# A change to a kernel

A Trainium2 kernel in Tile. Each change is traced through the code before it is run; then its result is given, and at the end why.

## The inputs

From the reference program:

~~~python
D_MODEL = 1024
BATCH = 1
SEQ = 1024
DEPTH = 1
N_RET_HEADS = 4
RET_QK_DIM = 128
RET_V_DIM = 2 * RET_QK_DIM
RET_QK_W = N_RET_HEADS * RET_QK_DIM
RET_V_W = N_RET_HEADS * RET_V_DIM
CHUNK = 128
ROPE_BASE = 10000.0
POOL_WINDOWS = (2, 4, 8, 16)
POOL_GROUPS = len(POOL_WINDOWS)
POOL_GROUP_DIM = 128
POOL_W = POOL_GROUPS * POOL_GROUP_DIM
D_FF = 4 * D_MODEL
IN_COLS = 2 * RET_QK_W + 2 * RET_V_W + POOL_W + 2 * D_MODEL
EPS = 1e-6
kernel_name = "hybrid_retention_pool_gated_block"
_drawn_inputs = setup_inputs
def setup_inputs(seed: int = 0) -> dict:
    key = jax.random.key(seed)
    ks = jax.random.split(key, 16)
    L = DEPTH
    f32 = jnp.float32
    def nrm(k, shape, fan_in):
        return jax.random.normal(k, shape, f32) * (fan_in ** -0.5)
    def gain(k, shape):
        return 1.0 + 0.02 * jax.random.normal(k, shape, f32)
    return {
        "x": jax.random.normal(ks[0], (BATCH, SEQ, D_MODEL), f32),
        "ln_mix": gain(ks[1], (L, D_MODEL)),
        "w_in": nrm(ks[2], (L, D_MODEL, IN_COLS), D_MODEL),
        "b_gate": 0.02 * jax.random.normal(ks[3], (L, 2 * D_MODEL), f32),
        "gn_gain": gain(ks[4], (L, RET_V_W)),
        "w_ret_up": nrm(ks[5], (L, RET_V_W, D_MODEL), RET_V_W),
        "pool_w": nrm(ks[6], (L, POOL_GROUPS, POOL_GROUP_DIM, POOL_GROUP_DIM), POOL_GROUP_DIM),
        "pool_scale": gain(ks[7], (L, POOL_W)),
        "w_pool_up": nrm(ks[8], (L, POOL_W, D_MODEL), POOL_W),
        "w_o": nrm(ks[9], (L, D_MODEL, D_MODEL), D_MODEL),
        "ln_mlp": gain(ks[10], (L, D_MODEL)),
        "w_up": nrm(ks[11], (L, D_MODEL, D_FF), D_MODEL),
        "w_down": nrm(ks[12], (L, D_FF, D_MODEL), D_FF),
        "ln_final": gain(ks[13], (D_MODEL,)),
    }
def setup_inputs(seed=0):
    import zlib
    import numpy as np
    out = dict(_drawn_inputs(seed))
    spreads = {}
    factors = {'ln_mix': 3.295,
     'b_gate': 8.0,
     'gn_gain': 30.74,
     'pool_scale': 23.947,
     'ln_mlp': 12.996,
     'ln_final': 7.477}
    for name, (base, spread) in spreads.items():
        noise = np.random.default_rng([zlib.crc32(name.encode()), seed]).standard_normal(out[name].shape)
        drawn = base * np.exp(spread * noise) if base else spread * noise
        out[name] = __import__('jax').numpy.asarray(drawn.astype(out[name].dtype))
    for name, factor in factors.items():
        out[name] = (out[name] * factor).astype(out[name].dtype)
    return out
~~~

## The kernel

This version passes the check below.

~~~python
from contextlib import ExitStack
import numpy as np
import concourse.bass as bass
import concourse.tile as tile
from concourse import mybir
from concourse._compat import with_exitstack
from concourse.masks import make_identity
F32 = mybir.dt.float32
F32R = mybir.dt.float32r
AF = mybir.ActivationFunctionType
ALU = mybir.AluOpType
PSUM = bass.MemoryType.PSUM
P = 128
D = 1024
S = 1024
KT = D // P
TT = S // P
HALF = 512
NH = 4
DK = 128
DV = 256
CH = 128
WINDOWS = (2, 4, 8, 16)
DFF = 4096
NF = DFF // P
NJ = NF // 2
NLAST = 4
EPS = 1e-6
GAMMA = [1.0 - 2.0 ** (-5.0 - h) for h in range(NH)]
V_LNM, V_GNG, V_BG, V_PSC, V_LNL, V_LNF, V_N = 0, 8, 16, 32, 36, 44, 52
@with_exitstack
def block_kernel(ctx: ExitStack, tc: tile.TileContext, a: dict, out: bass.AP):
    nc = tc.nc
    ctx.enter_context(nc.allow_low_precision("float32 operands are carried as exact pairs"))
    consts = ctx.enter_context(tc.tile_pool(name="consts", bufs=1))
    apool = ctx.enter_context(tc.tile_pool(name="apool", bufs=1))
    wpool = ctx.enter_context(tc.tile_pool(name="wpool", bufs=4))
    rpool = ctx.enter_context(tc.tile_pool(name="rpool", bufs=2))
    stat = ctx.enter_context(tc.tile_pool(name="stat", bufs=2))
    pmm = ctx.enter_context(tc.tile_pool(name="pmm", bufs=5, space=PSUM))
    paux = ctx.enter_context(tc.tile_pool(name="paux", bufs=3, space=PSUM))
    nc.scalar.preload_act_table_set("sigmoid_and_others")
    idle = apool.tile([P, HALF], mybir.dt.bfloat16, tag="a", name="idle", bufs=5)
    nc.vector.memset(idle, 0.0)
    awake = pmm.tile([P, HALF], F32, tag="mm", name="awake")
    for i in range(12):
        nc.tensor.matmul(awake, idle[:, :P], idle, start=True, stop=True)
    ident = consts.tile([P, P], F32, name="ident")
    make_identity(nc, ident)
    ones = consts.tile([P, 2], F32, name="ones")
    nc.gpsimd.memset(ones, 1.0)
    nhalf = consts.tile([P, 4], F32, name="nhalf")
    nc.gpsimd.memset(nhalf, -0.5)
    vec = consts.tile([P, V_N], F32, name="vec")
    decays = consts.tile([P, 3, NH], F32, name="decays")
    mask = consts.tile([P, NH, CH], F32, tag="mask", name="mask")
    corr = consts.tile([P, 4, 16], F32, name="corr")
    BUFS = {"h": 16, "r": 16, "a": 5, "e": 4}
    def a_tile(tag, name, dtype=F32, shape=(P, S)):
        return apool.tile(list(shape), dtype, tag=tag, name=name, bufs=BUFS[tag])
    def pair_tile(tag, name):
        return a_tile(tag, name, F32R, (P, 2, HALF))
    def mm_bank(name):
        return pmm.tile([P, HALF], F32, tag="mm", name=name)
    def aux_bank(name):
        return paux.tile([P, HALF], F32, tag="aux", name=name)
    def w_tile(name, dtype=F32R):
        return wpool.tile([P, 2 * S], dtype, tag="w", name=name)
    def load_raw(src, name):
        raw = rpool.tile([P, S], F32, tag="raw", name=f"raw_{name}")
        nc.sync.dma_start(raw, src)
        return raw
    def split_weights(raw, hi, lo, on_vector=False):
        if on_vector:
            nc.vector.tensor_copy(hi, raw)
        else:
            nc.scalar.activation(hi, raw, AF.Copy)
        nc.vector.tensor_tensor(lo, raw, hi.bitcast(F32), ALU.subtract)
    def load_split(src, hi, lo, name):
        split_weights(load_raw(src, name), hi, lo)
    def load_piece(src, name, cols=P, raw=None, on_vector=False):
        w = w_tile(name)
        raw = raw if raw is not None else load_raw(src, name)
        split_weights(raw, w[:, :S], w[:, S:], on_vector)
        return w.rearrange("p (s k j) -> p s k j", s=2, j=cols)
    def load_wide(src, name, raws=None):
        whi, wlo = w_tile(name + "_hi"), w_tile(name + "_lo")
        for i in range(2):
            sl = slice(i * S, (i + 1) * S)
            raw = raws[i] if raws else load_raw(src[i], f"{name}_{i}")
            split_weights(raw, whi[:, sl], wlo[:, sl])
        return [w.rearrange("p (k j) -> p k j", j=256) for w in (whi, wlo)]
    PASSES = ((0, 0), (0, 1), (1, 0))
    def product(ps, nk, stationary, moving, ks=None):
        for k in ks or range(nk):
            for i, (sa, sb) in enumerate(PASSES):
                nc.tensor.matmul(
                    ps, stationary(k, sa), moving(k, sb),
                    start=k == 0 and i == 0, stop=k == nk - 1 and i == len(PASSES) - 1,
                )
    def feature_major(ps, w, x, half, nk=KT, j0=0, ks=None):
        product(
            ps, nk,
            lambda k, s: w[:, s, k, j0 : j0 + P],
            lambda k, s: x[k][half][:, s, :],
            ks,
        )
    def split_pair(dst, src):
        nc.scalar.activation(dst[:, 0, :], src, AF.Copy)
        nc.vector.tensor_tensor(dst[:, 1, :], src, dst[:, 0, :].bitcast(F32), ALU.subtract)
    def split_scaled(dst, ps, scale):
        nc.scalar.activation(dst[:, 0, :], ps, AF.Copy, scale=scale)
        nc.vector.scalar_tensor_tensor(
            dst[:, 1, :], ps, scale, dst[:, 0, :].bitcast(F32), ALU.mult, ALU.subtract
        )
    def rstd_of(ssq, name, n):
        tag = f"rstd_{name}" if name[0] == "a" else "rstd"
        rstd = stat.tile([P, n], F32, tag=tag, name=f"rstd_{name}")
        if name[0] == "z":
            nc.scalar.activation(rstd, ssq, AF.Copy, scale=1.0 / D, bias=EPS)
        else:
            nc.vector.tensor_scalar(rstd, ssq, 1.0 / D, EPS, ALU.mult, ALU.add)
        nc.gpsimd.tensor_tensor(rstd, rstd, nhalf[:, :n], ALU.pow)
        return rstd
    def spread(rstd, n, name):
        ps = aux_bank(f"spread_{name}")
        for t in range(n):
            nc.tensor.transpose(
                ps[:, t * P : (t + 1) * P], rstd[:, t : t + 1].to_broadcast([P, P]), ident
            )
        return ps[:, : n * P]
    def token_rstd(sums, name):
        n = sums[0].shape[1] // P
        ps = aux_bank(f"sums_{name}")
        for t in range(n):
            for i, part in enumerate(sums):
                nc.tensor.matmul(
                    ps[:, t : t + 1], part[:, t * P : (t + 1) * P], ones[:, :1],
                    start=i == 0, stop=i == len(sums) - 1,
                )
        return spread(rstd_of(ps[:, :n], name, n), n, name)
    dram = ctx.enter_context(tc.tile_pool(name="dram", bufs=1, space=bass.MemoryType.DRAM))
    def dram_tile(name, shape):
        return dram.tile(list(shape), F32, name=name)
    B11, B21, B22, T1, T2, T3, T4 = range(7)
    class Unit:
        def __init__(self, name, src, tags="a"):
            self.name, self.ws, self.tags = name, {}, tags
            raw = w_tile(f"raw_{name}", F32)
            nc.sync.dma_start(raw, src)
            raw = raw.rearrange("p (b j) -> p b j", b=4)
            a11, a12, a22, a21 = (raw[:, i, :] for i in range(4))
            tmp = w_tile(f"tmp_{name}", F32).rearrange("p (b j) -> p b j", b=4)
            self.p1, self.u2, self.u4, s3 = (tmp[:, i, :] for i in range(4))
            s1, s2, s4 = a21, a11, a12
            self.made = {
                B11: (a11,),
                T2: (s2, (s3, a11, a21), (s1, a21, a22), (s2, s1, a11)),
                T1: (s1,), T3: (s3,), B21: (a12,), B22: (s4, (s4, a12, s2)), T4: (a22,),
            }
        def stationary(self, x):
            if x not in self.ws:
                src, *adds = self.made[x]
                for dst, u, v in adds:
                    nc.vector.tensor_tensor(dst, u, v, ALU.add)
                tag = self.tags[len(self.ws) % len(self.tags)]
                self.ws[x] = pair_tile(tag, f"w{x}_{self.name}")
                split_pair(self.ws[x], src)
            return self.ws[x]
        def begin(self, *xs):
            for x in xs:
                self.stationary(x)
            return self
    def seven(unit, moving, done, late=False, opened=None, after=None):
        name, p1, u2, u4 = unit.name, unit.p1, unit.u2, unit.u4
        def mult(ps, x, ks=range(4), start=True):
            w = unit.stationary(x)
            for k in ks:
                for n, (sa, sb) in enumerate(PASSES):
                    nc.tensor.matmul(
                        ps, w[:, sa, k * P : (k + 1) * P], moving[x][k][:, sb, :],
                        start=start and k == 0 and n == 0, stop=k == 3 and n == 2,
                        skip_group_check=not start,
                    )
        X, Y = mm_bank(f"ps_X{name}"), aux_bank(f"ps_Y{name}")
        Z, V = mm_bank(f"ps_Z{name}"), mm_bank(f"ps_V{name}")
        groups = {B11: X, T2: Y, T1: Z, T3: V}
        rest = range(4)
        if late:
            rest = (3,)
            for x, ps in groups.items():
                mult(ps, x, range(3))
        if opened:
            opened()
        mult(X, B11, rest)
        nc.scalar.activation(p1, X, AF.Copy)
        mult(Y, T2, rest)
        nc.vector.tensor_tensor(u2, p1, Y, ALU.subtract)
        mult(X, B21, start=False)
        done(0, 0, X)
        if after:
            after()
        mult(Z, T1, rest)
        nc.vector.tensor_tensor(u4, u2, Z, ALU.add)
        mult(V, T3, rest)
        done(1, 1, V, u4)
        mult(Z, B22, start=False)
        done(0, 1, Z, u2)
        mult(V, T4, start=False)
        done(1, 0, V, u2)
    def token_blocks(lo, hi):
        return lo[:, :HALF], lo[:, HALF:], hi[:, :HALF], hi[:, HALF:]
    xT = a["xT"].rearrange("(k p) t -> p k t", p=P)
    hT = [[None, None] for _ in range(KT)]
    nc.scalar.dma_start(vec, a["vec"])
    raw_q = rpool.tile([P, S], F32, tag="raw", name="raw_w_qT0")
    xt = [[None] * (KT // 2) for _ in range(2)]
    def load_xT(half, pairs=range(KT // 2)):
        for kp in pairs:
            xt[half][kp] = a_tile("r", f"xT{half}_{kp}", shape=(P, 2, HALF))
            nc.sync.dma_start(
                xt[half][kp], xT[:, 2 * kp : 2 * kp + 2, half * HALF : (half + 1) * HALF]
            )
    xs = []
    def load_x(half):
        for t in range(4 * half, 4 * half + 4):
            xs.append(a_tile("r", f"x_{t}"))
            nc.sync.dma_start(xs[t], a["x"][t * P : (t + 1) * P, :])
    xt[0][0] = a_tile("r", "xT0_0", shape=(P, 2, HALF))
    nc.sync.dma_start(raw_q[:, :HALF], a["w_fm"][0][:, :HALF])
    nc.scalar.dma_start(xt[0][0][:, 0, :], xT[:, 0, :HALF])
    nc.sync.dma_start(xt[0][0][:, 1, :], xT[:, 1, :HALF])
    load_xT(0, (1,))
    nc.sync.dma_start(raw_q[:, HALF:], a["w_fm"][0][:, HALF:])
    raw_k = load_raw(a["w_fm"][4], "w_kT0")
    load_xT(0, (2, 3))
    load_xT(1)
    R1 = a_tile("e", "R1")
    load_x(0)
    cosT, sinT = a_tile("r", "cosT"), a_tile("r", "sinT")
    nc.sync.dma_start(cosT, a["cosT"])
    nc.sync.dma_start(sinT, a["sinT"])
    raw_q1 = load_raw(a["w_fm"][1], "w_qT1")
    load_x(1)
    raw_v = [load_raw(a["w_v"][0][0], "w_v0_0")]
    raw_v.append(load_raw(a["w_v"][0][1], "w_v0_1"))
    for t, name in ((mask, "mask"), (decays, "decays"), (corr, "corr")):
        nc.sync.dma_start(t, a[name])
    def gained_half(half, ks=range(KT)):
        for k in ks:
            hT[k][half] = pair_tile("h", f"hT{k}_{half}")
            split_scaled(
                hT[k][half], xt[half][k // 2][:, k % 2, :], vec[:, V_LNM + k : V_LNM + k + 1]
            )
    w_q = w_tile("w_qT0").rearrange("p (s n) -> p s n", s=2)
    for sl in (slice(0, HALF), slice(HALF, S)):
        split_weights(raw_q[:, sl], w_q[:, 0, sl], w_q[:, 1, sl], on_vector=True)
        if sl.start == 0:
            gained_half(0, range(4))
    w_first = {"qT0": w_q.rearrange("p s (k j) -> p s k j", j=P)}
    w_first["kT0"] = load_piece(None, "w_kT0", raw=raw_k)
    gained_half(0, range(4, KT))
    gained_half(1)
    w_first["qT1"] = load_piece(None, "w_qT1", raw=raw_q1)
    rstd1 = []
    for half in range(2):
        sl = slice(half * HALF, (half + 1) * HALF)
        ssq = stat.tile([P, 4], F32, tag="ssq", name=f"ssq_a{half}")
        for t in range(4):
            xh = xs[half * 4 + t]
            nc.scalar.activation(xh, xh, AF.Square, accum_out=ssq[:, t : t + 1])
        rstd1.append(rstd_of(ssq, f"a{half}", 4))
        nc.vector.tensor_copy(R1[:, sl], spread(rstd1[half], 4, f"a{half}"))
        nc.vector.tensor_tensor(cosT[:, sl], cosT[:, sl], R1[:, sl], ALU.mult)
        nc.vector.tensor_tensor(sinT[:, sl], sinT[:, sl], R1[:, sl], ALU.mult)
    def rotary(*wanted):
        ws, dsts = {}, {}
        for col, name in wanted:
            w = w_first.pop(name, None)
            ws[name] = w if w is not None else load_piece(a["w_fm"][col], f"w_{name}")
            dsts[name] = a_tile("r", name)
        order = [(name, half) for half in range(2) for _, name in wanted]
        for name, half in order:
            dst = dsts[name]
            sl = slice(half * HALF, (half + 1) * HALF)
            ps = mm_bank(f"ps_{name}_{half}")
            feature_major(ps, ws[name], hT, half)
            tmp = a_tile("r", f"rot_{name}_{half}", shape=(P, HALF))
            nc.vector.tensor_tensor(dst[:, sl], ps, cosT[:, sl], ALU.mult)
            nc.vector.tensor_tensor(tmp[64:, :], ps[:64, :], sinT[:64, sl], ALU.mult)
            nc.vector.tensor_tensor(tmp[:64, :], ps[64:, :], sinT[64:, sl], ALU.mult)
            nc.vector.tensor_tensor(dst[:, sl], dst[:, sl], tmp, ALU.add)
        return [dsts[name] for _, name in wanted]
    def values(h):
        w = load_wide(a["w_v"][h], f"w_v{h}", raw_v if h == 0 else None)
        v = []
        for pr in range(TT // 2):
            vt = a_tile("r", f"v{h}_{pr}", F32R, (P, 2, 2, DV))
            ps = mm_bank(f"ps_v{h}_{pr}")
            half = pr // 2
            for i in range(2):
                c0 = (pr % 2 * 2 + i) * P
                product(
                    ps[:, i * DV : (i + 1) * DV], KT,
                    lambda k, s: hT[k][half][:, s, c0 : c0 + P],
                    lambda k, s: w[s][:, k, :],
                )
            for i in range(2):
                t = pr % 2 * 2 + i
                split_scaled(
                    vt[:, :, i, :], ps[:, i * DV : (i + 1) * DV], rstd1[half][:, t : t + 1]
                )
            v.append(vt)
        return v
    def exact(ps, lhs, rhs, start=True, stop=True):
        for n, (sa, sb) in enumerate(PASSES):
            nc.tensor.matmul(
                ps, lhs(sa), rhs(sb), start=start and n == 0, stop=stop and n == len(PASSES) - 1
            )
    retn_dram = dram_tile("retn_dram", (KT, P, S))
    def retain(h, qT, kT, v):
        kz, scm = [], []
        for half in range(2):
            ps = aux_bank(f"ps_kt{h}_{half}")
            for t in range(4):
                c = half * 4 + t
                nc.tensor.transpose(
                    ps[:, t * CH : (t + 1) * CH], kT[:, c * CH : (c + 1) * CH], ident
                )
            kz.append(pair_tile("r", f"kz{h}_{half}"))
            split_scaled(kz[half], ps, decays[:, 0, h : h + 1])
            ps = aux_bank(f"ps_s{h}_{half}")
            for t in range(4):
                c = half * 4 + t
                sl = slice(c * CH, (c + 1) * CH)
                nc.tensor.matmul(
                    ps[:, t * CH : (t + 1) * CH], kT[:, sl], qT[:, sl], start=True, stop=True
                )
            pc = ps.rearrange("p (c i) -> p c i", i=CH)
            nc.vector.tensor_tensor(
                pc, pc, mask[:, h : h + 1, :].to_broadcast([P, 4, CH]), ALU.mult
            )
            scm.append(pair_tile("r", f"scm{h}_{half}"))
            split_pair(scm[half], ps)
        def chunk(pairs, c):
            return lambda s: pairs[c // 4][:, s, c % 4 * CH : (c % 4 + 1) * CH]
        def v_of(c):
            return lambda s: v[c // 2][:, s, c % 2, :]
        qp = [pair_tile("r", f"qp{h}_{i}") for i in range(2)]
        for i in range(2):
            split_pair(qp[i], qT[:, i * HALF : (i + 1) * HALF])
        st = a_tile("r", f"st{h}", shape=(P, 4, DV))
        sp = []
        decay = float(GAMMA[h] ** CH)
        for pr in range(4):
            ps = aux_bank(f"ps_kv{h}_{pr}")
            sp.append(a_tile("r", f"sp{h}_{pr}", F32R, (P, 2, 2, DV)))
            for c in range(pr * 2, min(pr * 2 + 2, TT - 1)):
                i = c % 2
                pc = ps[:, i * DV : (i + 1) * DV]
                exact(pc, chunk(kz, c), v_of(c))
                new = st[:, c % 4, :]
                if c == 0:
                    nc.vector.tensor_copy(new, pc)
                else:
                    nc.vector.scalar_tensor_tensor(
                        new, st[:, (c - 1) % 4, :], decay, pc, ALU.mult, ALU.add
                    )
                split_pair(sp[pr][:, :, i, :], new)
        def st_of(c):
            return lambda s: sp[(c - 1) // 2][:, s, (c - 1) % 2, :]
        rn = []
        for half in range(2):
            rt = a_tile("a", f"rn{h}_{half}", shape=(P, 4, DV))
            bst = stat.tile([P, 4, 6], F32, tag="bst", name=f"bst{h}_{half}", bufs=2)
            mv = stat.tile([P, 4, 2], F32, tag="mv", name=f"mv{h}_{half}", bufs=2)
            rs = stat.tile([P, 4], F32, tag="rs", name=f"rs{h}_{half}", bufs=2)
            for pr in range(2):
                ps = aux_bank(f"ps_ret{h}_{half}_{pr}")
                for i in range(2):
                    c = half * 4 + pr * 2 + i
                    pc = ps[:, i * DV : (i + 1) * DV]
                    exact(pc, chunk(scm, c), v_of(c), stop=c == 0)
                    if c > 0:
                        exact(pc, chunk(qp, c), st_of(c), start=False)
                nc.scalar.activation(
                    rt[:, 2 * pr : 2 * pr + 2, :].rearrange("p c e -> p (c e)"), ps, AF.Copy
                )
            for t in range(4):
                nc.vector.bn_stats(bst[:, t, :], rt[:, t, :])
                nc.vector.bn_aggr(mv[:, t, :], bst[:, t, :])
            nc.vector.tensor_scalar(
                rs, mv[:, :, 1], decays[:, 2, h : h + 1], EPS, ALU.mult, ALU.add
            )
            nc.gpsimd.tensor_tensor(rs, rs, nhalf, ALU.pow)
            nc.vector.tensor_scalar(rs, rs, decays[:, 1, h : h + 1], None, ALU.mult)
            nb = stat.tile([P, 4], F32, tag="nb", name=f"nb{h}_{half}", bufs=2)
            nc.vector.scalar_tensor_tensor(nb, mv[:, :, 0], -1.0, rs, ALU.mult, ALU.mult)
            for t in range(4):
                nc.scalar.activation(
                    rt[:, t, :], rt[:, t, :], AF.Identity,
                    bias=nb[:, t : t + 1], scale=rs[:, t : t + 1],
                )
            rn.append(rt)
        return rn
    def transposed(h, rn):
        for e in range(2):
            dst = a_tile("e", f"retn{h}_{e}")
            for half in range(2):
                ps = aux_bank(f"ps_rt{h}_{e}_{half}")
                for t in range(4):
                    nc.tensor.transpose(
                        ps[:, t * P : (t + 1) * P], rn[half][:, t, e * P : (e + 1) * P], ident
                    )
                nc.scalar.activation(dst[:, half * HALF : (half + 1) * HALF], ps, AF.Copy)
            nc.gpsimd.dma_start(retn_dram[2 * h + e], dst)
    q, k, v = [None] * NH, [None] * NH, [None] * NH
    q[0], k[0] = rotary((0, "qT0"), (NH, "kT0"))
    (q[1],) = rotary((1, "qT1"))
    v[0] = values(0)
    for h in range(NH):
        n = h + 1
        if n < NH:
            if n > 1:
                (q[n],) = rotary((n, f"qT{n}"))
            (k[n],) = rotary((NH + n, f"kT{n}"))
        rn = retain(h, q[h], k[h], v[h])
        if n < NH:
            transposed(h, rn)
        if n < NH:
            v[n] = values(n)
    u_dram = dram_tile("u_dram", (4, P, S))
    hx = [[None] * 4 for _ in range(7)]
    for k in range(4):
        hx[B11][k], hx[B21][k], hx[B22][k] = hT[k][0], hT[k + 4][0], hT[k + 4][1]
    def pool_input(g):
        w = load_piece(a["w_fm"][8 + g], f"w_pu{g}")
        u = a_tile("e", f"u{g}")
        for half in range(2):
            sl = slice(half * HALF, (half + 1) * HALF)
            ps = mm_bank(f"ps_pu{g}_{half}")
            feature_major(ps, w, hT, half)
            nc.scalar.activation(u[:, sl], ps, AF.Copy)
        nc.gpsimd.dma_start(u_dram[g], u)
    def mixed_blocks(k):
        xw = w_tile(f"xw{k}", F32).rearrange("p (i t) -> p i t", i=2)
        nc.gpsimd.dma_start(xw, a["xT"].rearrange("(i k p) t -> k p i t", i=2, p=P)[k])
        for i in range(2):
            f = k + 4 * i
            nc.scalar.activation(
                xw[:, i, :], xw[:, i, :], AF.Copy, scale=vec[:, V_LNM + f : V_LNM + f + 1]
            )
        l0, l1, h0, h1 = token_blocks(xw[:, 0, :], xw[:, 1, :])
        for t, dst, x, y, op in (
            (T1, l0, l0, l1, ALU.subtract), (T3, l1, h1, l1, ALU.subtract),
            (T2, h1, h1, l0, ALU.add), (T4, h0, h1, h0, ALU.subtract),
        ):
            nc.vector.tensor_tensor(dst, x, y, op)
            hx[t][k] = pair_tile("r", f"hx{t}_{k}")
            split_pair(hx[t][k], dst)
    pool_input(0)
    for g in range(1, 4):
        pool_input(g)
        mixed_blocks(g - 1)
    first_mx = Unit("mx0", a["w_mix"][0]).begin(B11)
    mixed_blocks(3)
    transposed(NH - 1, rn)
    ret_dram = dram_tile("ret_dram", (KT, P, S))
    rt_dram = dram_tile("rt_dram", (4, 2, P, 2, HALF))
    sg_dram = dram_tile("sg_dram", (2 * KT, P, S))
    def mixer_unit(i, first=None, after=None):
        swish = i < 4
        f0 = i if swish else (i - 4) // 4 * KT + i % 4
        tiles = (f0, f0 + 4)
        o = [a_tile("h", f"mx{i}_{f}") for f in tiles]
        if swish:
            for m, f in enumerate(tiles):
                nc.gpsimd.dma_start(o[m], retn_dram[f])
        left = [2, 2]
        def done(m, half, ps, add=None):
            sl = slice(half * HALF, (half + 1) * HALF)
            dst, f = o[m][:, sl], tiles[m]
            sign = -1.0 if m else 1.0
            if swish:
                t = rpool.tile([P, HALF], F32, tag="raw", name=f"sw{f}_{half}")
                z = t
            else:
                z = ps if add is None else dst
            y = ps
            if add is not None:
                nc.vector.tensor_tensor(z, add, ps, ALU.add)
                y = z
            if swish:
                nc.vector.scalar_tensor_tensor(z, y, sign, R1[:, sl], ALU.mult, ALU.mult)
                nc.scalar.activation(z, z, AF.Silu)
                nc.vector.scalar_tensor_tensor(
                    dst, dst, vec[:, V_GNG + f : V_GNG + f + 1], z, ALU.mult, ALU.mult
                )
            else:
                nc.vector.tensor_tensor(z, y, R1[:, sl], ALU.mult)
                nc.scalar.activation(
                    dst, z, AF.Sigmoid, scale=sign, bias=vec[:, V_BG + f : V_BG + f + 1]
                )
            left[m] -= 1
            if not left[m]:
                nc.gpsimd.dma_start(ret_dram[f] if swish else sg_dram[f], o[m])
            if swish and not any(left):
                l0, l1, h0, h1 = token_blocks(*o)
                t = [a_tile("e", f"rt{i}_{j}", shape=(P, 2, HALF)) for j in range(2)]
                t1, t3, t2, t4 = t[0][:, 0, :], t[0][:, 1, :], t[1][:, 0, :], t[1][:, 1, :]
                for dst, x, y, op in (
                    (t1, l0, l1, ALU.subtract), (t3, h1, l1, ALU.subtract),
                    (t2, h1, t1, ALU.add), (t4, t2, h0, ALU.subtract),
                ):
                    nc.vector.tensor_tensor(dst, x, y, op)
                for j in range(2):
                    nc.gpsimd.dma_start(rt_dram[i, j], t[j])
        seven(first or Unit(f"mx{i}", a["w_mix"][i]), hx, done, late=bool(first), after=after)
    yp_dram = dram_tile("yp_dram", (4, P, S))
    def pool(g):
        win = WINDOWS[g]
        u = rpool.tile([P, S], F32, tag="raw", name=f"uf{g}")
        nc.sync.dma_start(u, u_dram[g])
        nc.vector.tensor_tensor(u, u, R1, ALU.mult)
        cur, step = u, 1
        two = [a_tile("e", f"win{g}_{i}") for i in range(min(2, win // 2))]
        while step < win:
            nx = two[(step.bit_length() - 1) % 2]
            nc.vector.tensor_copy(nx[:, :step], cur[:, :step])
            nc.vector.tensor_tensor(nx[:, step:], cur[:, step:], cur[:, : S - step], ALU.add)
            cur = nx
            step *= 2
        nc.vector.tensor_tensor(cur[:, :16], cur[:, :16], corr[:, g, :], ALU.mult)
        nc.vector.scalar_tensor_tensor(cur, cur, 1.0 / win, u, ALU.mult, ALU.subtract)
        pw = consts.tile([P, 2, P], F32R, tag="mask", name=f"pw{g}")
        pw_raw = rpool.tile([P, P], F32, tag="raw", name=f"pw_raw{g}")
        nc.sync.dma_start(pw_raw, a["pool_w"][:, g * P : (g + 1) * P])
        split_pair(pw, pw_raw)
        y = rpool.tile([P, S], F32, tag="raw", name=f"yp{g}")
        for half in range(2):
            sl = slice(half * HALF, (half + 1) * HALF)
            pooled = pair_tile("e", f"pooled{g}_{half}")
            split_pair(pooled, cur[:, sl])
            ps = aux_bank(f"ps_pw{g}_{half}")
            exact(ps, lambda s: pw[:, s, :], lambda s: pooled[:, s, :])
            nc.scalar.activation(
                y[:, sl], ps, AF.Copy, scale=vec[:, V_PSC + g : V_PSC + g + 1]
            )
        nc.gpsimd.dma_start(yp_dram[g], y)
    RET_AT = {0: (B11,), 2: (T2,), 4: (T1,), 8: (B21, T4)}
    ypT = []
    mixed = [None] * KT
    def pooled_operands():
        for g in range(4):
            y = a_tile("e", f"yf{g}")
            nc.sync.dma_start(y, yp_dram[g])
            ypT.append([pair_tile("h", f"ypT{g}_{half}") for half in range(2)])
            for half in range(2):
                split_pair(ypT[g][half], y[:, half * HALF : (half + 1) * HALF])
    rx = [[None] * 4 for _ in range(7)]
    def ret_operands(*steps):
        def pair(x, k, src):
            rx[x][k] = pair_tile("h" if x in (B21, B22, T4) else "r", f"rx{x}_{k}")
            split_pair(rx[x][k], src)
        def block(*srcs):
            raw = rpool.tile([P, 2, HALF], F32, tag="raw", name="rb")
            for i, src in enumerate(srcs):
                nc.sync.dma_start(raw[:, i, :], src)
            return raw
        for step in steps:
            if step in (T2, T4, B11):
                for k in (0, 2):
                    raw = block(*(
                        ret_dram[k + i][:, :HALF] if step == B11
                        else rt_dram[k + i, 1, :, int(step == T4), :] for i in range(2)
                    ))
                    for i in range(2):
                        pair(step, k + i, raw[:, i, :])
            else:
                for k in range(4):
                    if step == T1:
                        raw = block(rt_dram[k, 0, :, 0, :], rt_dram[k, 0, :, 1, :])
                    else:
                        raw = block(ret_dram[k + 4][:, :HALF], ret_dram[k + 4][:, HALF:])
                    pair(step, k, raw[:, 0, :])
                    pair({T1: T3, B21: B22}[step], k, raw[:, 1, :])
    BESIDE = dict(zip((4, 5, 6, 7), range(4)))
    for i in range(12):
        mixer_unit(i, first_mx if i == 0 else None, pooled_operands if i == 11 else None)
        if i in BESIDE:
            pool(BESIDE[i])
    w_po = [load_piece(a["w_pool"][i], f"w_po{i}", cols=256) for i in range(2)]
    for f in range(KT):
        if f in (2, 4):
            w_po.append(load_piece(a["w_pool"][f // 2 + 1], f"w_po{f // 2 + 1}", cols=256))
        w = w_po[f // 2]
        if f in RET_AT:
            ret_operands(*RET_AT[f])
        m = mixed[f] = a_tile("h" if f < 4 else "e", f"m{f}")
        nc.sync.dma_start(m, sg_dram[KT + f])
        for half in range(2):
            sl = slice(half * HALF, (half + 1) * HALF)
            ps = mm_bank(f"ps_yp{f}_{half}")
            feature_major(ps, w, ypT, half, nk=4, j0=(f % 2) * P)
            nc.vector.tensor_tensor(m[:, sl], m[:, sl], ps, ALU.mult)
        if f == 6:
            first_ret = Unit("ret0", a["w_ret"][0]).begin(B11)
    ret_operands(*RET_AT[8])
    mixT = [None] * KT
    def ret_unit(i, first=None):
        tiles = (i, i + 4)
        gates = [rpool.tile([P, S], F32, tag="raw", name=f"sga{f}") for f in tiles]
        for m, f in enumerate(tiles):
            nc.sync.dma_start(gates[m], sg_dram[f])
        unit = first or Unit(f"ret{i}", a["w_ret"][i])
        left = [2, 2]
        def done(m, half, ps, add=None):
            sl = slice(half * HALF, (half + 1) * HALF)
            dst, gate, y = mixed[tiles[m]][:, sl], gates[m][:, sl], ps
            if add is not None:
                y = {(1, 1): unit.p1, (0, 1): unit.u4, (1, 0): unit.u2}[m, half]
                nc.vector.tensor_tensor(y, add, ps, ALU.add)
            nc.vector.scalar_tensor_tensor(
                gate, y, -1.0 if m else 1.0, gate, ALU.mult, ALU.mult
            )
            nc.vector.tensor_tensor(dst, dst, gate, ALU.add)
            left[m] -= 1
            if not left[m]:
                f = tiles[m]
                mixT[f] = [pair_tile("r", f"mixT{f}_{h}") for h in range(2)]
                for h in range(2):
                    split_pair(mixT[f][h], mixed[f][:, h * HALF : (h + 1) * HALF])
        seven(unit, rx, done, late=bool(first))
    for i in range(4):
        ret_unit(i, first_ret if i == 0 else None)
    x1_dram = dram_tile("x1_dram", (KT, P, S))
    act_dram = [dram_tile(f"act_dram{i}", (NJ, P, 2, HALF)) for i in range(3)]
    act_dram.append(dram_tile("act_dram3", (NJ, P, HALF)))
    sums2 = a_tile("a", "sums2", shape=(P, 2, HALF))
    def add_squares(sums, src, first, name, spare=None):
        if first:
            nc.scalar.activation(sums, src, AF.Square)
        else:
            sq = (spare or mm_bank)(f"sq_{name}")[:, : src.shape[1]]
            nc.scalar.activation(sq, src, AF.Square)
            nc.vector.tensor_tensor(sums, sums, sq, ALU.add)
    h2 = [[None] * 4 for _ in range(7)]
    def moving_operands(dst, k, lo, hi, tag):
        def pair(i, src):
            dst[i][k] = pair_tile(tag, f"mv{i}_{k}")
            split_pair(dst[i][k], src)
        l0, l1 = lo[:, :HALF], lo[:, HALF:]
        h0, h1 = hi[:, :HALF], hi[:, HALF:]
        pair(B11, l0)
        nc.vector.tensor_tensor(l0, l0, l1, ALU.subtract)
        pair(T1, l0)
        nc.vector.tensor_tensor(l1, h1, l1, ALU.subtract)
        pair(T3, l1)
        pair(B22, h1)
        nc.vector.tensor_tensor(h1, h1, l0, ALU.add)
        pair(T2, h1)
        pair(B21, h0)
        nc.vector.tensor_tensor(h0, h1, h0, ALU.subtract)
        pair(T4, h0)
    early = (0, 4, 1, 5, 2, 6)
    for k in range(4):
        x1, gained = {}, {}
        order = [(f, half) for f in (k, k + 4) for half in range(2)]
        if k == 3:
            order = [(f, half) for half in range(2) for f in (k, k + 4)]
        ws, banks = {}, {}
        for f in (k, k + 4):
            ws[f] = load_piece(a["w_o"][f], f"w_o{f}")
            if k == 0:
                for half in range(2):
                    banks[f, half] = mm_bank(f"ps_o{f}_{half}")
                    feature_major(banks[f, half], ws[f], mixT, half, ks=early)
        for n, (f, half) in enumerate(order):
            if k == 3 and n == 1:
                first_up = Unit("up0", a["w_up"][0], "ae").begin(B11, T2, T1, T3)
            if f not in x1:
                x1[f] = a_tile("e", f"x1_{f}")
                nc.gpsimd.dma_start(x1[f], a["xT"][f * P : (f + 1) * P, :])
                gained[f] = a_tile("h", f"gained{f}")
            sl = slice(half * HALF, (half + 1) * HALF)
            if k == 0:
                ps = banks[f, half]
                feature_major(ps, ws[f], mixT, half, ks=(3, 7))
            else:
                ps = mm_bank(f"ps_o{f}_{half}")
                feature_major(ps, ws[f], mixT, half)
            nc.vector.tensor_tensor(x1[f][:, sl], x1[f][:, sl], ps, ALU.add)
            add_squares(sums2[:, half, :], x1[f][:, sl], f == 0, f"{f}_{half}")
            nc.scalar.activation(
                gained[f][:, sl], x1[f][:, sl], AF.Copy,
                scale=vec[:, V_LNL + f : V_LNL + f + 1],
            )
        for f in (k, k + 4):
            nc.gpsimd.dma_start(x1_dram[f], x1[f])
        moving_operands(h2, k, gained[k], gained[k + 4], "h" if k < 2 else "r")
    R2 = a_tile("a", "R2")
    def token_scales():
        for half in range(2):
            sl = slice(half * HALF, (half + 1) * HALF)
            nc.vector.tensor_copy(R2[:, sl], token_rstd([sums2[:, half, :]], f"b{half}"))
    def up(j):
        o = [a_tile(t, f"act{i}_{j}", shape=(P, 2, HALF)) for i, t in enumerate("rrhh")]
        b11, t2, b21, t1, t3, b22, t4 = (o[i // 2][:, i % 2, :] for i in range(7))
        R = [R2[:, :HALF], R2[:, HALF:]]
        def squared_relu(dst, src, half, op):
            nc.vector.scalar_tensor_tensor(dst, src, 0.0, R[half], op, ALU.mult)
            nc.scalar.activation(dst, dst, AF.Square)
        def done(m, half, ps, add=None):
            dst = ((b11, t3), (b21, b22))[m][half]
            if add is not None:
                nc.vector.tensor_tensor(dst, add, ps, ALU.add)
            squared_relu(dst, ps if add is None else dst, half, ALU.min if m else ALU.max)
            if (m, half) == (0, 1):
                nc.vector.tensor_tensor(t1, b11, t3, ALU.subtract)
                nc.vector.tensor_tensor(t3, b22, t3, ALU.subtract)
                nc.vector.tensor_tensor(t2, b22, t1, ALU.add)
                nc.gpsimd.dma_start(act_dram[0][j], o[0])
                nc.gpsimd.dma_start(act_dram[2][j], o[2])
            if (m, half) == (1, 0):
                nc.vector.tensor_tensor(t4, t2, b21, ALU.subtract)
                nc.gpsimd.dma_start(act_dram[1][j], o[1])
                nc.gpsimd.dma_start(act_dram[3][j], t4)
        seven(
            Unit(f"up{j}", a["w_up"][j], "ae") if j else first_up, h2, done, late=j == 0,
            opened=None if j else token_scales, after=begin_down if j == NJ - 1 else None,
        )
    outT = out.rearrange("(f p) t -> f p t", p=P)
    UNITS = range(4)
    T0, TH = slice(0, HALF), slice(HALF, S)
    x1 = [None] * KT
    def load_x1(i):
        t = w_tile(f"x1b_{i}", F32).rearrange("p (h t) -> p h t", h=2)
        nc.vector.tensor_copy(t[:, :, :1], pu[i][:, 1:, :1].to_broadcast([P, 2, 1]))
        for h in range(2):
            x1[i + 4 * h] = t[:, h, :]
            nc.sync.dma_start(t[:, h, :], x1_dram[i + 4 * h])
    def load_row(j, name):
        t = a_tile("r", name)
        nc.sync.dma_start(t, a["w_down"][j * P : (j + 1) * P, :])
        return t[:, :HALF], t[:, HALF:]
    halves = {}
    def load_half(j, c, name):
        if j % 2 == 0:
            halves[c] = a_tile("r", f"{name}_{j}", shape=(P, 2, HALF))
            for i in range(2):
                nc.sync.dma_start(
                    halves[c][:, i, :],
                    a["w_down"][(j + i) * P : (j + i + 1) * P, c * HALF : (c + 1) * HALF],
                )
        return halves[c][:, j % 2, :]
    def load_act(i, j):
        t = a_tile("r", f"ad{i}_{j}", shape=(P, 2, HALF))
        nc.sync.dma_start(t, act_dram[i][j])
        return t[:, 0, :], t[:, 1, :]
    def row_sums(j, name):
        t = rpool.tile([P, 2, HALF], F32, tag="raw", name=f"{name}{j}")
        return t[:, 0, :], t[:, 1, :]
    def pair(src, name):
        t = pair_tile("h", name)
        split_pair(t, src)
        return t
    def add(dst, x, y):
        nc.vector.tensor_tensor(dst, x, y, ALU.add)
    def operands_a(j):
        (a11, a21), a22 = load_row(j, f"wa_lo{j}"), load_half(j + NJ, 1, "wa_hi")
        b11, t2 = load_act(0, j)
        first = pair(a11, f"da11_{j}"), pair(b11, f"db11_{j}")
        s1, s2 = row_sums(j, "sa")
        add(s1, a21, a22)
        add(s2, s1, a11)
        return first, (pair(s2, f"ds2_{j}"), pair(t2, f"dt2_{j}"))
    def operands_b(j):
        (a12, a22), a21 = load_row(j + NJ, f"wb_hi{j}"), load_half(j, 1, "wb_lo")
        b21, t1 = load_act(1, j)
        first = pair(a12, f"da12_{j}"), pair(b21, f"db21_{j}")
        s1, _ = row_sums(j, "sb")
        add(s1, a21, a22)
        return first, (pair(s1, f"ds1_{j}"), pair(t1, f"dt1_{j}"))
    def operands_c(j):
        (a11, a21), (a12, a22) = load_row(j, f"wc_lo{j}"), load_row(j + NJ, f"wc_hi{j}")
        t3, b22 = load_act(2, j)
        s3, s4 = row_sums(j, "sc")
        add(s3, a11, a21)
        first = pair(s3, f"ds3_{j}"), pair(t3, f"dt3_{j}")
        add(s4, a12, a22)
        add(s4, s4, s3)
        return first, (pair(s4, f"ds4_{j}"), pair(b22, f"db22_{j}"))
    t4s = {}
    def operands_d(j):
        a22 = load_half(j + NJ, 1, "wd_hi")
        if j % 2 == 0:
            t4s[0] = a_tile("r", f"ad3_{j}", shape=(P, 2, HALF))
            for i in range(2):
                nc.sync.dma_start(t4s[0][:, i, :], act_dram[3][j + i])
        return ((pair(a22, f"da22_{j}"), pair(t4s[0][:, j % 2, :], f"dt4_{j}")),)
    plan = [(ops, j) for ops in (operands_a, operands_b, operands_c, operands_d) for j in range(NJ)]
    ready = []
    def prepare(n):
        while len(ready) < min(n, len(plan)):
            ops, j = plan[len(ready)]
            ready.append(ops(j))
    def begin_down():
        prepare(2)
    for j in range(NJ):
        up(j)
    def step(banks, wx, j, start=True, units=UNITS, c0=0, n=HALF):
        w, x = wx
        for i in units:
            for m, (sa, sb) in enumerate(PASSES):
                nc.tensor.matmul(
                    banks[i][:, c0 : c0 + n], w[:, sa, i * P : (i + 1) * P],
                    x[:, sb, c0 : c0 + n],
                    start=start and j == 0 and m == 0, stop=j == NJ - 1 and m == 2,
                    skip_group_check=not start,
                )
    def four(name, tag="mm"):
        first = [mm_bank(f"{name}0")]
        return first + [(mm_bank if tag == "mm" else aux_bank)(f"{name}{i}") for i in range(1, 4)]
    sums_all = a_tile("a", "sums3")
    def spare(name):
        return a_tile("h", name, shape=(P, HALF))
    def run(n, j, first, second=None, start=(True, True)):
        prepare(n + 3)
        for banks, wx, st in zip((first, second), ready[n], start):
            step(banks, wx, j, start=st)
        ready[n] = None
    def sweep(s, *args, then=None, **kw):
        for j in range(NJ):
            run(s * NJ + j, j, *args, **kw)
            if then:
                then(j)
    X, Y = four("ps_dnX"), four("ps_dnY", "aux")
    sweep(0, X, Y)
    pu = [a_tile("a", f"pu{i}", shape=(P, 2, HALF)) for i in UNITS]
    p1, u2 = [t[:, 0, :] for t in pu], [t[:, 1, :] for t in pu]
    u4s = [a_tile("e", f"u4_{i}", shape=(P, 2, HALF)) for i in range(2)]
    u4 = [u4s[i // 2][:, i % 2, :] for i in UNITS]
    for i in UNITS:
        nc.scalar.activation(p1[i], X[i], AF.Copy)
    for i in UNITS:
        nc.vector.tensor_tensor(u2[i], p1[i], Y[i], ALU.subtract)
    Z = four("ps_dnZ", "aux")
    def residual(j):
        if j % 2 == 0 and j < 8:
            load_x1(j // 2)
        if j % 2 == 1 and 2 < j < 11:
            i = j // 2 - 1
            add(x1[i][:, TH], x1[i][:, TH], u2[i])
            y = x1[i + 4][:, T0]
            nc.vector.tensor_tensor(y, y, u2[i], ALU.subtract)
    sweep(1, X, Z, start=(False, True), then=residual)
    for i in UNITS:
        add(x1[i][:, T0], x1[i][:, T0], X[i])
    V = four("ps_dnV")
    for i in UNITS:
        add(u4[i], u2[i], Z[i])
    def second_residual(j):
        if j < 4:
            add_squares(sums_all[:, T0], x1[j][:, T0], j == 0, f"z0_{j}", spare)
            y = x1[j + 4][:, TH]
            nc.vector.tensor_tensor(y, y, u4[j], ALU.subtract)
    sweep(2, V, Z, start=(True, False), then=second_residual)
    for i in UNITS:
        y = x1[i + 4][:, TH]
        nc.vector.tensor_tensor(y, y, V[i], ALU.subtract)
    for i in UNITS:
        add(x1[i][:, TH], x1[i][:, TH], Z[i])
    for f in range(KT):
        add_squares(sums_all[:, TH], x1[f][:, TH], f == 0, f"z1_{f}", spare)
    gained = {}
    def gain(f, tokens):
        half, i = tokens is TH, f // 2
        if f % 2 == 0:
            gained[half, i] = a_tile("r", f"o{int(half)}_{i}", shape=(P, 2, HALF))
        nc.scalar.activation(
            gained[half, i][:, f % 2, :], x1[f][:, tokens], AF.Copy,
            scale=vec[:, V_LNF + f : V_LNF + f + 1],
        )
    def finish(i, t0, n, R3):
        o = gained[t0 >= HALF, i][:, :, t0 % HALF : t0 % HALF + n]
        nc.vector.tensor_tensor(
            o, o, R3.rearrange("p (o t) -> p o t", o=1).to_broadcast([P, 2, n]), ALU.mult
        )
        nc.sync.dma_start(
            outT[2 * i : 2 * i + 2, :, t0 : t0 + n].rearrange("f p t -> p f t"), o
        )
    def normalize(j):
        if j < 4:
            gain(2 * j, TH)
            gain(2 * j + 1, TH)
        if j == 3:
            R3 = token_rstd([sums_all[:, TH]], "z1")
            for i in UNITS:
                finish(i, HALF, HALF, R3)
        if 4 <= j < 8:
            gain(j - 4, T0)
    for j in range(NJ - NLAST):
        run(3 * NJ + j, j, V, start=(False,))
        normalize(j)
    prepare(len(plan))
    def last(i, c0, n):
        for j in range(NJ - NLAST, NJ):
            step(V, ready[3 * NJ + j][0], j, start=False, units=(i,), c0=c0, n=n)
        y = x1[i + 4][:, c0 : c0 + n]
        nc.vector.tensor_tensor(y, y, V[i][:, c0 : c0 + n], ALU.subtract)
    for c0 in (0, 256):
        c = slice(c0, c0 + 256)
        for i in UNITS:
            last(i, c0, 256)
            x = x1[i + 4][:, c]
            sq = spare(f"sq_z0_{i + 4}_{c0}")[:, :256]
            nc.scalar.activation(sq, x, AF.Square)
            if i < 3:
                add(sums_all[:, c], sums_all[:, c], sq)
            f = i + 4
            if f % 2 == 0 and c0 == 0:
                gained[False, f // 2] = a_tile("r", f"o0_{f // 2}", shape=(P, 2, HALF))
            nc.scalar.activation(
                gained[False, f // 2][:, f % 2, c], x, AF.Copy,
                scale=vec[:, V_LNF + f : V_LNF + f + 1],
            )
        ps = token_rstd([sums_all[:, c], sq], f"z0_{c0}")
        for i in UNITS:
            finish(i, c0, 256, ps)
def _tables():
    f32 = np.float32
    half = DK // 2
    inv = (f32(10000.0) ** (-np.arange(half, dtype=f32) * f32(2.0) / f32(DK))).astype(f32)
    ang = (np.arange(S, dtype=f32)[:, None] * inv[None, :]).astype(np.float64)
    cos, sin = np.cos(ang).T, np.sin(ang).T
    cosT = np.concatenate([cos, cos], 0).astype(f32)
    sinT = np.concatenate([sin, -sin], 0).astype(f32)
    mask = np.zeros((P, NH, CH), np.float64)
    decays = np.zeros((P, 3, NH), np.float64)
    i = np.arange(CH, dtype=np.float64)
    for h, g in enumerate(GAMMA):
        mask[:, h] = np.where(i[None, :] >= i[:, None], g ** -(i[:, None] + 1.0), 0.0)
        xi = g ** (i + 1.0) * DK ** -0.5
        decays[:, 0, h] = g ** (CH - 1.0 - i)
        decays[:, 1, h] = xi
        decays[:, 2, h] = xi * xi
    corr = np.ones((P, 4, 16), f32)
    for g, w in enumerate(WINDOWS):
        for t in range(w):
            corr[:, g, t] = w / (t + 1.0)
    return {
        "cosT": cosT, "sinT": sinT, "mask": mask.astype(f32),
        "decays": decays.astype(f32), "corr": corr,
    }
def _pieces(w, cols):
    k, n = w.shape[0] // P, w.shape[1] // cols
    return np.ascontiguousarray(
        w.reshape(k, P, n, cols).transpose(2, 1, 0, 3)
    )
def _wide(w):
    n = w.shape[1] // 256
    return np.ascontiguousarray(
        w.reshape(2, 4, P, n, 256).transpose(3, 0, 2, 1, 4).reshape(n, 2, P, S)
    )
def _units(w, first, second):
    k = w.reshape(2, 4, P, -1, P)
    blocks = [k[0][..., first, :], k[1][..., first, :], k[1][..., second, :], k[0][..., second, :]]
    return np.ascontiguousarray(np.stack(blocks).transpose(3, 2, 0, 1, 4)).reshape(-1, P, 2 * S)
def _columns(v):
    return np.asarray(v).reshape(-1, P).T
def kernel(**inputs):
    import concourse.bacc as bacc
    from concourse.bass_utils import run_bass_kernel_spmd as run
    i = {k: np.asarray(v) for k, v in inputs.items()}
    w_in = i["w_in"][0]
    fm = np.concatenate([w_in[:, :1024], w_in[:, 2048:]], axis=1)
    arrays = {
        "x": i["x"][0],
        "vec": np.concatenate(
            [_columns(i[n][0]) for n in ("ln_mix", "gn_gain", "b_gate", "pool_scale", "ln_mlp")]
            + [_columns(i["ln_final"])],
            axis=1,
        ),
        "xT": i["x"][0].T,
        "w_fm": _pieces(
            np.concatenate([fm[:, :1024], fm[:, 2048:2560]], axis=1), P
        ).reshape(-1, P, S),
        "w_mix": np.concatenate(
            [_units(fm[:, n * P : (n + KT) * P], np.arange(4), np.arange(4, 8)) for n in (8, 20, 28)]
        ),
        "w_v": _wide(w_in[:, 1024:2048]),
        "w_ret": _units(i["w_ret_up"][0], np.arange(4), np.arange(4, 8)),
        "pool_w": i["pool_w"][0].transpose(1, 0, 2).reshape(P, -1),
        "w_pool": _pieces(i["w_pool_up"][0], 256).reshape(-1, P, S),
        "w_o": _pieces(i["w_o"][0], P).reshape(-1, P, S),
        "w_up": _units(i["w_up"][0], np.arange(NJ), np.arange(NJ, NF)),
        "w_down": i["w_down"][0],
    }
    arrays.update(_tables())
    arrays = {f"in_{k}_dram": np.ascontiguousarray(v) for k, v in arrays.items()}
    nc = bacc.Bacc("TRN2", target_bir_lowering=False, num_devices=1)
    aps = {
        k[3:-5]: nc.dram_tensor(k, v.shape, mybir.dt.from_np(v.dtype), kind="ExternalInput").ap()
        for k, v in arrays.items()
    }
    out = nc.dram_tensor("out_0_dram", (D, S), F32, kind="ExternalOutput").ap()
    with tile.TileContext(nc, schedule_with_timeline_sim=True) as tc:
        block_kernel(tc, aps, out)
    r = run(nc, [arrays], core_ids=[0])
    return r.results[0]["out_0_dram"].T.reshape(1, S, D)
~~~

## The check

Each version is built for the chip and then run in the instruction-level simulator with its race detector on. The run must end, and the outputs must be finite and agree with the reference within bounds. A version can fail by a data race, a semaphore race, a deadlock, NaN or inf, wrong values, a read of memory that it has not written, or a refusal by the build. The simulator fills memory that was never written with NaN and refuses most reads of bytes that still belong to an earlier tile. Tile gives a tile its slot at its first write; tiles of one tag take their slots in the order in which the code first writes them, while other ready work may be reordered; a deadlock over slots is found when the kernel is built.

## Change 1, to the kernel above

~~~diff
--- before.py
+++ after.py
@@ -606,13 +606,20 @@
         if f == 6:
             first_ret = Unit("ret0", a["w_ret"][0]).begin(B11)
     ret_operands(*RET_AT[8])
-    mixT = [None] * KT
+    mixT, w_o = [None] * KT, {}
     def ret_unit(i, first=None):
         tiles = (i, i + 4)
-        gates = [rpool.tile([P, S], F32, tag="raw", name=f"sga{f}") for f in tiles]
+        unit = first or Unit(f"ret{i}", a["w_ret"][i])
+        if i < 3:
+            gates = [rpool.tile([P, S], F32, tag="raw", name=f"sga{f}") for f in tiles]
+        else:
+            gates = w_tile("sga3", F32).rearrange("p (i t) -> p i t", i=2)
+            gates = [gates[:, m, :] for m in range(2)]
         for m, f in enumerate(tiles):
             nc.sync.dma_start(gates[m], sg_dram[f])
-        unit = first or Unit(f"ret{i}", a["w_ret"][i])
+        if i == 3:
+            for f in (0, 4):
+                w_o[f] = load_piece(a["w_o"][f], f"w_o{f}")
         left = [2, 2]
         def done(m, half, ps, add=None):
             sl = slice(half * HALF, (half + 1) * HALF)
@@ -670,7 +677,7 @@
             order = [(f, half) for half in range(2) for f in (k, k + 4)]
         ws, banks = {}, {}
         for f in (k, k + 4):
-            ws[f] = load_piece(a["w_o"][f], f"w_o{f}")
+            ws[f] = w_o.pop(f, None) or load_piece(a["w_o"][f], f"w_o{f}")
             if k == 0:
                 for half in range(2):
                     banks[f, half] = mm_bank(f"ps_o{f}_{half}")
~~~

### Trace

1. The hunks in order.
 - `mixT, w_o = [None] * KT, {}`: adds a Python dict and no memory.
 - In `ret_unit`, `unit = first or Unit(...)` moves above the gates. It touches `wpool` tag "w" (bufs=4) through `raw_ret{i}` and `tmp_ret{i}`.
 - For i < 3 the gates stay in `rpool` tag "raw" (bufs=2). For i == 3 they become one `w_tile("sga3", F32)`, [P, 2*S] seen as [P, 2, S], in tag "w".
 - For i == 3, `w_o[0]` and `w_o[4]` are loaded by `load_piece`. This takes two tiles of tag "w" and two raws of tag "raw".
 - In the k loop, `ws[f] = w_o.pop(f, None) or load_piece(...)` consumes those two at k == 0.

2. Moving the Unit above the gates for i = 0, 1, 2. `Unit.__init__` issues `nc.sync.dma_start(raw, src)` into a "w" tile, and the gates are written by two DMAs into "raw" tiles. These are different pools, so the swap only changes the order of issue on the sync queue. The unit's DMA reads `a["w_ret"][i]`, an input, so nothing has to precede it but its slot. That slot comes from the previous units' `raw`/`tmp`. For i = 0, `first_ret` already exists. This closes.

3. The gate view at i == 3. `gates = w_tile("sga3", F32).rearrange("p (i t) -> p i t", i=2)` has 2048 fp32 per partition, and `gates[:, m, :]` is [P, 1024]. The source `sg_dram[f]` with f = 3, 7 is [P, S], so the shapes match. In `done`, `gates[m][:, sl]` is [P, 512], matching `dst` and `y`. The dtype is F32, as in the old gates. All `sg_dram` entries are written in `mixer_unit` for i = 4..11 by `nc.gpsimd.dma_start(... sg_dram[f], o[m])`. Indices 3 and 7 come from i = 7 (f0 = 3, tiles 3 and 7). Writer found.

4. The early `w_o` pieces. `load_piece(a["w_o"][f], ...)` reads an input, splits it into `w[:, :S]` and `w[:, S:]`, and returns a view "p (s k j)" with j = 128, k = 8, s = 2. The k == 0 consumer reads `w[:, s, k, j0:j0+P]`, the same view as before. The raws `raw_w_o0` and `raw_w_o4` need both "raw" slots. Their previous holders are `sga2` and `sga6`, released once ret2's `done` calls finish. Nothing in ret2 waits on these raws, so that tag is free of trouble.
 `w_o.pop(f, None) or load_piece(...)` takes the truth value of a view. What that object returns is not printed, and nothing is rested on it.

5. The question that matters is how many "w" tiles must be live together during ret3. The pool is `tc.tile_pool(name="wpool", bufs=4)`, and every `w_tile` has `tag="w"`, so there are four slots. A slot is taken at first write, in the order the code writes the tiles. The first writes from ret2 on are:
 - `raw_ret2`: DMA in `Unit("ret2")`.
 - `tmp_ret2`: first written in `seven` by `nc.scalar.activation(p1, X, AF.Copy)`, since p1 is `tmp[:, 0, :]`.
 - `raw_ret3`: DMA in `Unit("ret3")`.
 - `sga3`: the two gate DMAs.
 - `w_o0`: `nc.scalar.activation(hi, raw, AF.Copy)`.
 - `w_o4`: the same.
 - `tmp_ret3`: inside `seven(unit, rx, done, ...)`, called after all of the above. `__init__` only calls `w_tile(f"tmp_{name}", F32)` and takes views; it writes nothing. ret3 has no `begin`, and `stationary(B11)` has no adds, so B11 does not touch tmp.
 Thus `tmp_ret3` is the fifth tile written counting from `raw_ret3`.

6. Before that point `raw_ret2` and `tmp_ret2` occupy two slots and `raw_ret3` and `sga3` can take the other two. Once ret2 ends, its two slots are released and go to `w_o0` and `w_o4`. All four slots are then `raw_ret3`, `sga3`, `w_o0`, `w_o4`. `tmp_ret3` needs one of them to be released. Each one is tested for release without tmp:
 - `raw_ret3`: T2's recipe is `(s3, a11, a21)`, `(s1, a21, a22)`, `(s2, s1, a11)`. The first writes s3, a view of tmp, and reads raw. B22's recipe reads s3 through `(s4, a12, s2)` and the sums prepared by T2, and T4 reads a22 last. So raw's last reads lie behind the write of tmp.
 - `sga3`: it is read and written in all four `done` calls. `done(1, 1, V, u4)` needs u4, and u4 is a view of tmp. Release is behind tmp.
 - `w_o0` and `w_o4`: their last reads are `feature_major(ps, ws[f], mixT, half, ks=(3, 7))`. `mixT[3]` and `mixT[7]` are built in ret3's `done` when `left[m]` reaches 0, by `split_pair(mixT[f][h], mixed[f]...)`. Release is behind tmp again.
 In step 6 B22's addend was put as reading s3; it reads a12 and s2. Raw's release still sits behind tmp because T2's first add writes s3.

7. Could `tmp_ret3` obtain its slot earlier, ahead of `w_o4`? Tiles of one tag are first written in code order, and both loads stand before `seven(...)` in `ret_unit`. The write of p1 comes after the `w_o4` split. So tmp cannot overtake. Could a slot be free because an older holder was released? Older "w" tiles (the `w_po` pieces, ret1, ret2) are all released by then, and that is already counted: the four live tiles alone fill the tag.

8. How the old code fitted: during ret3 the live "w" tiles were `raw_ret3` and `tmp_ret3` only, with the gates in "raw". The two `w_o` pieces came after `tmp_ret3` in write order, so they took the slots of ret2 and made four. The change adds `sga3`, making five, and puts tmp last.

9. The remaining place, the k loop, pops f = 0 and 4 at k == 0 and loads for k = 1..3 as before. It is not reached in a schedule that cannot pass ret3.

10. Weighing. Shapes, dtypes and the writers of every new read agree. The certain fault, on any schedule that honours the write order, is that `tmp_ret3` waits for a slot of "w" whose four holders each wait, directly or through `mixT[3]`/`mixT[7]`, on `tmp_ret3`. No space total grows, since a tag's slots are fixed in number and `sga3`, [P, 2*S] in F32, has the size of the other tiles of "w". The forecast is a slot cycle found when the kernel is built, which counts as a deadlock.

Verdict before the run: it deadlocks (chance of passing: 4 in 100).

### Result

The version deadlocked.

~~~text
DeadlockException: Deadlock detected!
Tile mixT1_0_5341 (needed by I-5343, InstActivation from kernel.py::109) is waiting for a slot of tag 'r' of pool 'apool' (bufs=16); all of that tag's slots are held by mixT0_0_5195, mixT0_1_5196, mixT4_0_5219, mixT4_1_5220, rx3_0_4872, rx3_1_4881, rx3_2_4890, rx3_3_4899, rx4_0_4789, rx4_1_4792, rx4_2_4798, rx4_3_4801, rx5_0_4875, rx5_1_4884, rx5_2_4893, rx5_3_4902.
Tile x1_4_5775 (needed by I-5776, InstDMACopy from kernel.py::690) is waiting for a slot of tag 'e' of pool 'apool' (bufs=4); all of that tag's slots are held by m5_4935, m6_4965, m7_5001, x1_0_5754.
Tile tmp_ret3_5519 (needed by I-5553, InstTensorTensor from kernel.py::165) is waiting for a slot of tag 'w' of pool 'wpool' (bufs=4); all of that tag's slots are held by raw_ret3_5517, sga3_5520, w_o0_5523, w_o4_5528.
Tile raw_w_o2_5991 (needed by I-5992, InstDMACopy from kernel.py::71) is waiting for a slot of tag 'raw' of pool 'rpool' (bufs=2); all of that tag's slots are held by raw_w_o1_5828, raw_w_o5_5833.
If the tiles on a line above must be live at the same time, raise bufs= for their tag or give some of them another tag.
  line 1014, in kernel: with tile.TileContext(nc, schedule_with_timeline_sim=True) as tc:
~~~

## Trying a fix

Steps 5 and 6 found it: the message's tmp_ret3 waits for tag 'w' (bufs=4), held by raw_ret3, sga3, w_o0 and w_o4. One holder must be written after tmp_ret3; w_o4 can be, because the k loop already loads whatever is missing.

~~~diff
--- before.py
+++ after.py
@@ -619,6 +619,5 @@
             nc.sync.dma_start(gates[m], sg_dram[f])
         if i == 3:
-            for f in (0, 4):
-                w_o[f] = load_piece(a["w_o"][f], f"w_o{f}")
+            w_o[0] = load_piece(a["w_o"][0], "w_o0")
         left = [2, 2]
         def done(m, half, ps, add=None):
~~~

During ret3, raw_ret3, sga3, w_o0 and tmp_ret3 fill the four slots exactly. The load of w_o4 now follows in code order and gets a slot when ret3 releases raw, tmp or gates, none of which needs w_o4. No space is added. The waits on 'r', 'e' and 'raw' should clear once ret3 advances. The small remaining risk is a fault in the k loop that the deadlock hid. Chance of passing: 92 in 100.

The patched version passed the check.

The pass confirms that four "w" slots suffice once `w_o4` follows `tmp_ret3`; it covers this build and simulation, since the patched version was not run on a chip. The patch cures the fault and gives up the load of `w_o4` inside `ret_unit`. The hook `after` of `seven` is another place for it, untested. "One holder must be written after tmp_ret3" is too strong: moving a holder to another tag that has a slot for it would break the cycle too.

## Why change 1 failed

The case is decided by the stated slot rule: a slot is taken at first write, in code order within a tag, and `Unit.__init__` only makes views of tmp. Before the change the gates lay in "raw" and both `w_o` pieces were loaded after `seven`, so of ret3's scratch tile's four slots in "w" only one, that of `raw_ret3`, was held by an earlier tile whose release waits on it.

On a chip. The build stops while the instructions are being ordered, so no program exists and nothing reaches a chip.

The trace in hindsight. Steps 5 and 6 decided it. Step 6 first said "B22's recipe reads s3"; `(s4, a12, s2)` reads a12 and s2, as the same step corrects. Step 9 is false: "It is not reached in a schedule that cannot pass ret3". The message shows `x1_0`, `raw_w_o1` and `raw_w_o5` already holding slots, so parts of the k loop were scheduled. Step 4 left open the truth value of the popped view; the build got past that line and the patched version, which keeps it for f = 0, passed. Step 5 gave the `p1` copy as tmp's first write, which is its place in code order; the message shows an `InstTensorTensor`, the first add of T2, asking for the slot, and both stand after the `w_o4` load. Step 2 was loose for i = 1: `raw_ret1` can take a slot left by a `w_po` piece, so it need not wait for a previous unit.

To carry over. When loads or buffers are moved ahead of a computation into a shared Tile tag, list that tag's tiles by first write, not by `tile()` call, and check that no scratch tile first written later needs a slot whose holders all wait on it.
